# A change to a kernel

A Trainium2 kernel in Tile. Each change is traced through the code before it is run; then its result is given, and at the end why.

## The inputs

From the reference program:

~~~python
D_MODEL = 1024
BATCH = 1
SEQ = 256
DEPTH = 2
GRID_W = 64
CTX_LEN = 256
N_EVEN = (DEPTH + 1) // 2
N_ODD = DEPTH // 2
HEAD_DIM = 64
BLK = 128
A_HEADS = 4
A_DIM = 128
A_WIDTH = A_HEADS * A_DIM
A_CHUNK = 64
B_HEADS = 8
B_KV = 2
B_WIN = 128
C_HEADS = 8
C_KV = 2
D_HEADS = 8
NA_ROWS = 8
NA_COLS = 16
MIX_WIDTH = A_WIDTH + B_HEADS * HEAD_DIM
D_FF = 2816
ROPE_THETA = 10000.0
EPS = 1e-6
NEG = -1e30
EVEN_SPLITS = (A_WIDTH, A_WIDTH, A_WIDTH, A_WIDTH, 4 * A_HEADS, B_HEADS * HEAD_DIM, B_KV * HEAD_DIM, B_KV * HEAD_DIM)
ODD_SPLITS = (C_HEADS * HEAD_DIM, C_KV * HEAD_DIM, C_KV * HEAD_DIM, D_HEADS * HEAD_DIM, D_HEADS * HEAD_DIM, D_HEADS * HEAD_DIM)
EVEN_COLS = sum(EVEN_SPLITS)
ODD_COLS = sum(ODD_SPLITS)
f32 = jnp.float32
PLE_DIM = 256
BLOCK = 128
N_MIXERS = 3
LN_EPS = 1e-5
DEEPNORM_ALPHA = (2 * DEPTH) ** 0.25
DEEPNORM_BETA = (8 * DEPTH) ** -0.25
A_GROUPS = ((128, 1), (512, 4), (2048, 16))
A_HEADS_2 = D_MODEL // HEAD_DIM
B_KV_HEADS = 2
C_N_SEL = 16
def setup_inputs(seed=0):
    out = dict(first_inputs(seed))
    for name, value in second_inputs(seed + 1).items():
        if name != "x":
            out[name + "_2"] = value
    return out
def setup_inputs(seed=0):
    import zlib
    import numpy as np
    out = dict(_drawn_inputs(seed))
    spreads = {}
    factors = {'ada_b': 2.951,
     'norm_g': 8.0,
     'ffn_conv_b': 8.0,
     'mlstm_head_g': 8.0,
     'swa_qk_g': 8.0,
     'swa_sink': 8.0,
     'gqa_qk_g': 8.0,
     'na_qk_g': 8.0,
     'na_rpb': 8.0,
     'b_sinks_2': 8.0}
    for name, (base, spread) in spreads.items():
        noise = np.random.default_rng([zlib.crc32(name.encode()), seed]).standard_normal(out[name].shape)
        drawn = base * np.exp(spread * noise) if base else spread * noise
        out[name] = jnp.asarray(drawn.astype(out[name].dtype))
    for name, factor in factors.items():
        out[name] = (out[name] * factor).astype(out[name].dtype)
    return out
~~~

## The kernel

This version passes the check below. Parts that the changes do not touch are left out, as marked.

~~~python
from contextlib import ExitStack
import numpy as np
import concourse.bacc as _bacc
import concourse.bass as bass
import concourse.tile as _tile
from concourse import mybir
from concourse._compat import with_exitstack
F32 = mybir.dt.float32
F32R = mybir.dt.float32r
BF16 = mybir.dt.bfloat16
AF = mybir.ActivationFunctionType
ALU = mybir.AluOpType
# ... lines 13 to 30 left out
R_SWA = 0
R_GQA = 128
# ... lines 33 to 35 left out
R_N = 408
# ... lines 37 to 40 left out
T_AXC = 1280
T_AXS = 1408
# ... lines 43 to 58 left out
def _tables():
# ... lines 60 to 72 left out
    cs = np.cos(ang)
    sn = np.sin(ang) * sgn
    for b in range(2):
        t[:, T_AXC + 64 * b:T_AXC + 64 * b + 64] = cs[128 * b:128 * b + 128]
        t[:, T_AXS + 64 * b:T_AXS + 64 * b + 64] = sn[128 * b:128 * b + 128]
# ... lines 78 to 89 left out
    sn = np.concatenate([-np.sin(an), np.sin(an)], -1)
    for b in range(2):
        o = 64 * b
        t[:, T_NC + o:T_NC + o + 64] = cn[128 * b:128 * b + 128]
        t[:, T_NS + o:T_NS + o + 64] = sn[128 * b:128 * b + 128]
        t[:, T_PC + o:T_PC + o + 64] = cn[pm[128 * b:128 * b + 128]]
        t[:, T_PS + o:T_PS + o + 64] = sn[pm[128 * b:128 * b + 128]]
    c = 63 - i % 64
    st = np.clip(c - 8, 0, 48)
# ... lines 99 to 111 left out
def _plan():
    p = []
    def cols(name, c0, cn=256, k0=0, kn=8, kind="g"):
        p.append((kind, name, k0, kn, c0, cn))
    def ada(l, j, c):
        cols(("ada_w", l), 1024 * j + 256 * c, kind=("a", l, j, c))
    def adas(l, js):
        return [(l, j, c) for j in js for c in range(4)]
# ... lines 120 to 138 left out
    def spread(extra, start, tail=0):
        q = list(extra)
        body = p[start:]
        del p[start:]
        for x in body:
            p.append(x)
            if len(q) > tail:
                ada(*q.pop(0))
        while q:
            ada(*q.pop(0))
    e = ("even_w_in", 0)
    for c in range(4):
        ada(0, 1, c)
        ada(0, 0, c)
    n = len(p)
    for c0 in (2576, 2064, 2320, 512, 768, 0, 256, 1024, 1280):
        cols(e, c0)
    spread(adas(0, (2, 4)), n)
    n = len(p)
    wout(0, 1)
    cols(e, 1536)
    cols(e, 1792)
    wout(0, 0)
# ... lines 162 to 175 stand in the diff
        for g in range(3):
            for s in range(3):
                cols(a, 3072 * g + 1024 * s + 256 * hg)
        cols(a, 9216 + 256 * hg)
    for half in range(2):
        for n in range(2):
            cols(("a_w_out_2", 0), 512 * n, 512, 4 * half, 4)
    cols(("ple_w_proj_2", 0), 0, 1024, 0, 2)
    for n in range(4):
        cols(("ple_w_gate_2", 0), 256 * n)
    b = ("b_w_in_2", 0)
    cols(b, 1024)
    for hg in range(4):
        cols(b, 256 * hg)
        cols(b, 1280 + 256 * hg)
# ... lines 191 to 201 left out
class _K:
# ... lines 203 to 221 left out
    def nm(self, s):
        self.n += 1
        return f"{s}_{self.n}"
    def psum(self, tag, shape, bufs=None):
        kw = {} if bufs is None else {"bufs": bufs}
        n = int(np.prod(shape[1:]))
        t = self.ps.tile([128, 512], F32, tag=tag, name=self.nm(tag), **kw)
# ... lines 229 to 242 left out
    def e(self, *shape):
        n = int(np.prod(shape))
        v = self.tm.tile([128, 512], F32, tag="e", name=self.nm("e"))[:, 0:n]
# ... lines 246 to 252 left out
    def ptile(self, tag):
        return self.ap.tile([128, 512], F32, tag=tag, name=self.nm(tag))
    def small(self, shape, tag):
        return self.sm.tile(list(shape), F32, tag=tag, name=self.nm(tag))
    def wraw(self):
        t = self.raw_p.tile([128, 2048], F32, tag="raw", name=self.nm("raw"))
# ... lines 259 to 261 left out
    def split(self, raw, kn, cn):
# ... lines 263 to 265 left out
        hi = p.tile([128, 1024], F32R, tag="hi", name=self.nm("whi"))
        lo = p.tile([128, 1024], F32R, tag="lo", name=self.nm("wlo"))
        nc.scalar.copy(hi, raw)
        if self.pool_lo and self.ws % self.pool_lo == 0:
            nc.gpsimd.scalar_tensor_tensor(lo, raw, 1.0, hi.bitcast(F32), op0=ALU.mult, op1=ALU.subtract)
# ... lines 271 to 273 left out
    def prefetch(self, n):
        while len(self.ready) < n and self.wi < len(self.plan):
            kind, name, k0, kn, c0, cn = self.plan[self.wi]
            raw = self.wraw()
            if kind != "g":
                self.ready.append((kind, raw.rearrange("p (k c) -> p k c", k=kn)))
                continue
            W = []
            for x, (a, ka, b, cb) in enumerate(_subs(kn, cn)):
                W.append(self.split(raw[:, 1024 * x:1024 * x + 1024], ka, cb) + (a, ka, b, cb))
            self.ready.append((kind, W))
    def w(self):
        while True:
            self.prefetch(1)
            kind, W = self.ready.pop(0)
            self.prefetch(self.lookahead)
            if kind == "g":
                return W
            self.ada(kind, W)
    def flush_ada(self):
        while True:
# ... lines 295 to 297 left out
            kind, W = self.ready.pop(0)
            self.ada(kind, W)
    def mm_t(self, out, W, s, X, k0, first, last):
        nc = self.nc
        hi, lo, a, ka = W[0:4]
# ... lines 303 to 308 left out
    def gemm_t(self, W, X, n, evac, k0=0, parts=None, hooks=()):
        sl = lambda m: slice(128 * m, 128 * m + 128)
        parts = parts or [(0, n)]
        if W[0][2] != W[1][2]:
            ms = W[0][5] // 128
            accs = [self.pg(128, n) for _ in range(ms)]
            for i, (a, b) in enumerate(parts):
                Xp = [t[:, :, a:b] for t in X]
                for x in range(2):
                    for m in range(ms):
                        self.mm_t(accs[m][:, a:b], W[x], sl(m), Xp, k0, x == 0, x == 1)
                        if x and i == len(parts) - 1:
                            evac(m, accs[m])
        else:
            hooks = list(hooks)
            for i, (a, b) in enumerate(parts):
                Xp = [t[:, :, a:b] for t in X]
                for x in range(2):
                    for m in range(W[x][5] // 128):
                        acc = self.pg(128, n)
                        self.mm_t(acc[:, a:b], W[x], sl(m), Xp, k0, True, True)
                        if len(parts) > 1:
                            evac(W[x][4] // 128 + m, acc, a, b)
                        else:
                            evac(W[x][4] // 128 + m, acc)
# ... lines 334 to 337 left out
    def gemm_n(self, W, X, tb, out):
        nc = self.nc
        s = slice(tb * 128, tb * 128 + 128)
        for x in range(2):
            hi, lo, a, ka = W[x][0:4]
# ... lines 343 to 347 left out
    def constants(self):
# ... lines 349 to 360 left out
        nc.vector.tensor_scalar(th, th, 0.5, 0.5, op0=ALU.mult, op1=ALU.add)
# ... lines 362 to 368 left out
        self.mhalf = cst.tile([128, 8], F32, name="mhalf")
        nc.vector.memset(self.mhalf, -0.5)
        self.H = [cst.tile([128, KD, 512], F32R, name=f"H{i}") for i in range(2)]
        self.rows = cst.tile([128, R_N], F32, name="rows")
# ... lines 373 to 381 left out
    def ada(self, kind, raw):
        nc = self.nc
        _, l, j, c = kind
# ... lines 385 to 393 left out
        red = self.small([128, 2, 2], "adr")
        nc.vector.tensor_reduce(red, tp.rearrange("p q (g m) -> p q m g", g=4)[:, :, 0:2, :], axis=AX.X, op=ALU.add)
        o = self.mod[l][:, j, :, 2 * c:2 * c + 2].rearrange("p t q -> p q t")
        a0 = C_ADAB + 48 * l + 8 * j + 2 * c
        nc.vector.tensor_tensor(o, red, self.cols[:, a0:a0 + 2].unsqueeze(2).to_broadcast([128, 2, 2]), op=ALU.add)
        if j in (1, 4):
            g = C_NG + 16 * l + 8 * (j // 3) + 2 * c
            nc.vector.scalar_tensor_tensor(o, o, 1.0, self.cols[:, g:g + 2].unsqueeze(2).to_broadcast([128, 2, 2]),
                                           op0=ALU.add, op1=ALU.mult)
    def stat(self, n, tag="o"):
        return [self.psum(tag, (128, n), 1 if tag == "o" else 2), n, 0, None]
    def stat_add(self, st, src, square=True):
# ... lines 406 to 411 left out
        st[3] = sq
# ... lines 413 to 429 left out
    def stat_bcast(self, cs, nb):
        bc = self.pt(128, 128 * nb)
        for b in range(nb):
            self.nc.tensor.matmul(bc[:, 128 * b:128 * b + 128], cs[:, b:b + 1].to_broadcast([128, 128]), self.ident,
                                  start=True, stop=True)
        return bc
    def stat_rstd(self, st, eps):
        return self.stat_bcast(self.stat_pow(self.stat_col(st), eps, st[1] // 128), st[1] // 128)
    def stat_pow(self, col, eps, nb):
        nc = self.nc
        cs = self.small([128, nb], "ncol")
        nc.vector.tensor_scalar(cs, col, eps, None, op0=ALU.add)
        rs = self.small([128, nb], "nrs")
        nc.gpsimd.tensor_tensor(rs, cs, self.mhalf[:, 0:nb], op=ALU.pow)
        return rs
    def sumsq_bcast(self, src, n, eps, square=True, rstd=True):
        st = self.stat(n)
        for k in range(KD):
            self.stat_add(st, src(k), square)
        if rstd:
            return self.stat_rstd(st, eps)
        cs = self.small([128, n // 128], "ncol")
        self.nc.vector.tensor_copy(cs, self.stat_col(st))
        return self.stat_bcast(cs, n // 128)
    def stats(self, segs):
        return {t: self.stat(b - a, "s" if t else "o") for a, b, t in segs}
# ... lines 456 to 468 stand in the diff
        t0, t1 = segs[0][0], segs[-1][1]
        n = t1 - t0
        for k in ks:
            xr = self.e(n)
            nc.vector.tensor_mul(xr, self.xt[:, k, t0:t1], bc)
            fu = self.e(n)
            for a, b, t in segs:
                sl = slice(a - t0, b - t0)
                A = self.mod[l][:, 3 * w + 1, t, k:k + 1]
                B = self.mod[l][:, 3 * w, t, k:k + 1]
                nc.scalar.activation(H[0][:, k, h0 + a - t0:h0 + b - t0], xr[:, sl], AF.Identity, bias=B, scale=A)
                nc.gpsimd.tensor_scalar(fu[:, sl], xr[:, sl], A, B, op0=ALU.mult, op1=ALU.add)
            nc.vector.tensor_sub(H[1][:, k, h0:h0 + n], fu, H[0][:, k, h0:h0 + n].bitcast(F32))
    def hilo(self, hi, lo, src, scale=None):
        nc = self.nc
# ... lines 484 to 486 left out
        else:
            nc.scalar.activation(hi, src, AF.Copy if isinstance(scale, float) else AF.Identity, scale=scale)
            nc.vector.scalar_tensor_tensor(lo, src, scale, hi.bitcast(F32), op0=ALU.mult, op1=ALU.subtract)
# ... lines 490 to 493 left out
def _mlstm_gates(K, hp, pool, agw, H):
# ... lines 495 to 498 left out
    ws = [K.ptile("P") for _ in range(3)] + [K.ptile("PT") for _ in range(3)]
# ... lines 500 to 502 left out
    rst = [K.e(512) for _ in range(2)]
# ... lines 504 to 506 left out
    nc.vector.scalar_tensor_tensor(e1, f, -1.0, f, op0=ALU.mult, op1=ALU.max)
# ... lines 508 to 514 left out
    nc.vector.tensor_tensor_scan(F[a], rst[0][a], lf[a], 0.0, ALU.mult, ALU.add)
    nc.vector.tensor_tensor_scan(F[b, ::-1], rst[0][b, ::-1], lf[b, ::-1], 0.0, ALU.mult, ALU.add)
    nc.vector.tensor_sub(E, li, F)
    nc.vector.tensor_tensor_scan(ML[a], rst[1][a], E[a], NEG, ALU.add, ALU.max)
    nc.vector.tensor_tensor_scan(ML[b, ::-1], rst[1][b, ::-1], E[b, ::-1], NEG, ALU.add, ALU.max)
    C = hp.tile([36, 4], F32, name="Cc")
    nc.vector.memset(C, 0.0)
    order = ((0, 1, 2, 3), (1, 0, 3, 2))
    last = (lambda blk: 128 * blk + 127, lambda blk: 128 * blk)
    for d, r in ((0, a), (1, b)):
        o = order[d]
        for p in range(3):
            e = last[d](o[p])
            nc.vector.scalar_tensor_tensor(C[r, o[p + 1]:o[p + 1] + 1], ML[r, e:e + 1], C[r, o[p]:o[p] + 1],
                                           F[r, e:e + 1], op0=ALU.max, op1=ALU.add)
    v = lambda t: t.rearrange("p (b s) -> p b s", b=4)
    nc.vector.tensor_tensor(v(M), v(ML), C.unsqueeze(2).to_broadcast([36, 4, 128]), op=ALU.max)
# ... lines 532 to 535 left out
    for i in range(4):
        for j in range(i + 1, 4):
            pairs[i, j] = n
            for d, r in ((0, a), (1, b)):
                o = order[d]
                src = E[r, 128 * o[i]:128 * o[i] + 128] if j == i + 1 else EX[n - 1][r]
                e = last[d](o[j - 1])
                nc.vector.tensor_scalar(EX[n][r], src, F[r, e:e + 1], None, op0=ALU.add)
# ... lines 544 to 554 left out
    nc.vector.tensor_scalar(nid, idn, -1.0, None, op0=ALU.mult)
    return dict(M=M, cols=cols, pairs=pairs, order=order, nid=nid)
def _mlstm_head(K, pool, h, st, qT, kT, vN, tri):
    nc = K.nc
    W = {}
    PT = []
    offs = []
    ord_pos = [{blk: p for p, blk in enumerate(o)} for o in st["order"]]
    for d in range(2):
        r = h + 32 * d
        nm = K.pt(128, 512)
        nc.tensor.matmul(nm, st["nid"][:, r:r + 1].to_broadcast([36, 128]), st["M"], start=True, stop=True)
        md = K.e(512)
        nc.vector.tensor_tensor(md.rearrange("p (b s) -> p b s", b=4), nm.rearrange("p (b s) -> p b s", b=4),
                                tri[d].unsqueeze(1).to_broadcast([128, 4, 128]), op=ALU.add)
        pos = ord_pos[d]
        Wt = pool.tile([128, 1280], F32, tag="wt", name=K.nm("wt"), bufs=4)
        off = {}
        n = 0
        for i in range(4):
            for j in range(4):
# ... lines 576 to 579 left out
                src = md if i == j else nm
# ... lines 581 to 583 left out
        W[d] = Wt
        offs.append(off)
    for i in range(4):
        t0 = 0 if i < 2 else 256
        S = K.pscore(128, 512 - t0)
        nc.tensor.matmul(S, kT[:, h, 128 * i:128 * i + 128], qT[:, h, t0:512], start=True, stop=True)
        for d in range(2):
            js = [j for j in range(4) if (i, j) in offs[d]]
            runs = []
            for j in js:
                if runs and runs[-1][1] == j:
                    runs[-1][1] = j + 1
                else:
                    runs.append([j, j + 1])
            for j0, j1 in runs:
                o = offs[d][i, j0]
                w = W[d][:, o:o + 128 * (j1 - j0)]
                nc.vector.tensor_mul(w, S[:, 128 * j0 - t0:128 * j1 - t0], w)
    hn = pool.tile([128, 4, 128], F32, tag="hn", name=K.nm("hn"), bufs=2)
    ssq = K.small([128, 4], "hss")
    for j in range(4):
        o = K.pscore(128, 2, 129) if j % 2 else K.po(128, 2, 129)
        for d in range(2):
            iis = [i for i in range(4) if (i, j) in offs[d]]
            for x, i in enumerate(iis):
                f = offs[d][i, j]
                nc.tensor.matmul(o[:, d], W[d][:, f:f + 128], vN[:, i, h, :], start=(x == 0), stop=(x == len(iis) - 1))
        dn = K.small([128, 2], "dn")
        nc.vector.scalar_tensor_tensor(dn, o[:, :, 128], -1.0, st["cols"][:, 10 + j, h:h + 33:32], op0=ALU.mult,
                                       op1=ALU.max)
        nc.vector.tensor_tensor(dn, o[:, :, 128], dn, op=ALU.max)
        rc = K.small([128, 2], "drc")
        nc.vector.reciprocal(rc, dn)
        nc.scalar.activation(hn[:, j], o[:, 0, 0:128], AF.Identity, scale=rc[:, 0:1])
        nc.vector.scalar_tensor_tensor(hn[:, j], o[:, 1, 0:128], rc[:, 1:2], hn[:, j], op0=ALU.mult, op1=ALU.add)
        junk = pool.tile([128, 128], F32, tag="junk", name=K.nm("junk"), bufs=2)
        nc.scalar.activation(junk, hn[:, j], AF.Square, accum_out=ssq[:, j:j + 1])
    ms = K.small([128, 4], "hms")
    nc.vector.tensor_scalar(ms, ssq, 1.0 / 128.0, EPS, op0=ALU.mult, op1=ALU.add)
    rs = K.small([128, 4], "hrs")
    nc.gpsimd.tensor_tensor(rs, ms, K.mhalf[:, 0:4], op=ALU.pow)
    nc.vector.tensor_mul(hn, hn, rs.unsqueeze(2).to_broadcast([128, 4, 128]))
# ... lines 626 to 636 left out
def _score(K, out, q, k, stop=True):
    K.nc.tensor.matmul(out, q[0], k[0], start=True, stop=False)
    K.nc.tensor.matmul(out, q[1], k[1], start=False, stop=stop)
def _rms8(K, ps, n, mul=None):
# ... lines 641 to 643 left out
    ss = K.small([128, n], "qss")
    nc.vector.tensor_reduce(ss, sq, axis=AX.X, op=ALU.add)
    ms = K.small([128, n], "qms")
    if mul == "eighth":
        nc.vector.tensor_scalar(ms, ss, 64.0 * EPS, None, op0=ALU.add)
    else:
        nc.vector.tensor_scalar(ms, ss, 1.0 / 64.0, EPS, op0=ALU.mult, op1=ALU.add)
    return ms
def _pow(K, out, ms, n):
    K.nc.gpsimd.tensor_tensor(out, ms, K.mhalf[:, 0:n], op=ALU.pow)
# ... lines 654 to 658 left out
def _gain_tables(K, pool, g, cs, sn, name):
# ... lines 660 to 665 left out
    nc.vector.tensor_mul(C, cs, g.unsqueeze(1).to_broadcast([128, 2, 64]))
    nc.vector.tensor_mul(S, sn, gs.unsqueeze(1).to_broadcast([128, 2, 64]))
    return C, S
def _attn_pair(K, pr, nk, q, k, vv, ocol, scale=None, nscale=None, nsink=None, sink=None, masks=None, bias=None,
# ... lines 670 to 672 left out
    nb = K.small([128, 2], "nb")
    l = K.small([128, 2], "ls")
    rc = K.small([128, 2], "rc")
# ... lines 676 to 679 left out
    else:
        s2 = None
        S = [K.pscore(128, nk) for _ in range(2)]
# ... lines 683 to 692 left out
    if s2 is not None:
        nc.vector.tensor_reduce(nb, s2, axis=AX.X, op=ALU.max, negate=neg)
    else:
        for e in range(2):
            nc.vector.tensor_reduce(nb[:, e:e + 1], S[e], axis=AX.X, op=ALU.max, negate=neg)
    if scale is not None:
        nc.vector.tensor_mul(nb, nb, nscale)
    if nsink is not None:
        nc.vector.tensor_tensor(nb, nb, nsink, op=ALU.min)
    P = [K.ptile("P")[:, 0:nk] for _ in range(2)]
    for e in range(2):
        sc = 1.0 if scale is None else scale[:, e:e + 1]
        nc.scalar.activation(P[e], S[e], AF.Exp, bias=nb[:, e:e + 1], scale=sc, accum_out=l[:, e:e + 1])
    if nsink is not None:
        es = K.small([128, 2], "es")
        nc.vector.tensor_add(es, nb, sink)
# ... lines 709 to 713 left out
def _normalise(K, P, rc):
    nc = K.nc
    nc.vector.tensor_scalar(P[0], P[0], rc[:, 0:1], None, op0=ALU.mult)
    nc.gpsimd.tensor_scalar(P[1], P[1], rc[:, 1:2], 0.0, op0=ALU.mult, op1=ALU.add)
def _pv(K, P, kb, vv, ocol, ident):
# ... lines 719 to 727 left out
    else:
        PT = []
        for e in range(2):
            PT.append(K.ptile("PT")[:, 0:128 * kb].rearrange("p (b q) -> p b q", b=kb))
# ... lines 732 to 741 left out
def _layer0(K):
    nc, tc = K.nc, K.tc
    cols, rows = K.cols, K.rows
    segs = ((0, 256, 1), (256, 512, 0))
    with tc.tile_pool(name="h0", bufs=1) as hp, ExitStack() as es:
        H = K.H
        with tc.tile_pool(name="raw0", bufs=8) as rp:
# ... lines 749 to 757 left out
            nc.scalar.copy(bc, K.rstd(segs))
            K.lookahead = 0
            agw = K.split(agw, 8, 128)
            for c in range(5):
                if c < 4:
                    for _ in range(2):
                        K.ada(*K.ready.pop(0))
                if c:
                    K.modulate(0, 0, segs, H, bc, 0, (2 * c - 2, 2 * c - 1))
            K.lookahead = 1
            K.prefetch(1)
            nc.sync.dma_start(rows, K.aps["rows"].partition_broadcast(128))
        pool = es.enter_context(tc.tile_pool(name="l0", bufs=1))
        if K.stop == "h0":
            K.dump("h0", H[0].bitcast(F32)), K.dump("h0l", H[1].bitcast(F32))
            return
        kT = pool.tile([128, 4, 512], F32, name="kT")
        qT = pool.tile([128, 4, 512], F32, name="qT")
        mixb = [pool.tile([128, 4, 512], F32R, name=f"mixb{i}") for i in range(2)]
        with tc.tile_pool(name="att0", bufs=3) as ap, tc.tile_pool(name="swa", bufs=1) as sp:
            K.ap = ap
# ... lines 779 to 785 stand in the diff
            nc.gpsimd.tensor_copy(idb, K.ident)
            nsink = sp.tile([128, 8], F32, name="nsink")
            nc.vector.tensor_scalar(nsink, rows[:, R_SINK:R_SINK + 8], -1.0, None, op0=ALU.mult)
            for pr in range(4):
                o = K.po(128, 4, 128)
                kvh = pr // 2
                h2 = slice(2 * pr, 2 * pr + 2)
                for t in range(4):
                    nk = 256 if t < 2 else 512
                    masks = None if t < 2 else (((384, swm[0]),) if t == 2 else ((256, swm[1]),))
                    _attn_pair(K, pr, nk,
                               lambda e: [q["T"][e][:, pr, 128 * t:128 * t + 128]] * 2,
                               lambda e: [x[:, kvh, 0:nk] for x in kv["kT"]],
                               lambda e, b: kv["v"][:, b, 64 * kvh:64 * kvh + 64], o[:, t],
                               q["r"][:, t, h2], q["nr"][:, t, h2], nsink[:, h2],
                               rows[:, R_SINK + 2 * pr:R_SINK + 2 * pr + 2], masks, idm=idb)
                K.hilo(mixb[0][:, pr], mixb[1][:, pr], o.rearrange("p t q -> p (t q)"))
        for T, s in ((kT, 128.0 ** -0.5), (qT, 1.0)):
            for c in range(2):
                K.gemm_t(K.w(), H, 512, lambda m, g: nc.scalar.activation(T[:, 2 * c + m], g, AF.Copy, scale=s))
        with tc.tile_pool(name="mls", bufs=1) as mp:
            vN = mp.tile([128, 4, 4, 129], F32, name="vN")
            nc.gpsimd.memset(vN[:, :, :, 128:129], 1.0)
            for c in range(2):
                W = K.w()
                for t in range(2):
                    g = K.pg(128, 2, 256)
                    for b in range(2):
                        K.gemm_n(W, H, 2 * t + b, g[:, b])
# ... lines 815 to 818 left out
            for h in range(4):
                _mlstm_head(K, mp, h, st, qT, kT, vN, tri)
            hg2 = mp.tile([128, 4], F32, name="hg2")
            nc.vector.tensor_scalar(hg2, cols[:, C_HG:C_HG + 4], 0.5, None, op0=ALU.mult)
            _wout(K, 0, mixb, segs)
            def gate(h, g):
                ta = K.e(512)
                nc.scalar.activation(ta, g, AF.Tanh, scale=0.5)
                nc.vector.scalar_tensor_tensor(qT[:, h], ta, 1.0, qT[:, h], op0=ALU.add, op1=ALU.mult)
# ... lines 828 to 835 left out
            st = K.stats(segs)
            _wout(K, 0, mixa, segs, 0, ((256, 512), (0, 256)), st, K.norm(st[0], 0, 1, segs[1], 256))
# ... lines 838 to 841 left out
    return _ffn(K, 0, segs, st, K.stats)
# ... lines 843 to 852 left out
def _wout(K, l, mix, segs, k0=0, parts=None, st=None, hooks=()):
    nc = K.nc
    t0 = segs[0][0]
    def evac(m, g, lo=0, hi=512):
        for a, b, t in segs:
            if a - t0 < lo or b - t0 > hi:
                continue
            x = K.xt[:, m, a:b]
            nc.vector.scalar_tensor_tensor(x, g[:, a - t0:b - t0], K.mod[l][:, 2, t, m:m + 1], x, op0=ALU.mult,
                                           op1=ALU.add)
            if st:
                K.stat_add(st[t], x)
    for c in range(2):
        K.gemm_t(K.w(), mix, segs[-1][1] - t0, lambda m, g, *r: evac(4 * c + m, g, *r), k0, parts if c else None,
                 hooks if c else ())
def _ffn(K, l, segs, st, nxt=None):
    nc, tc, cols = K.nc, K.tc, K.cols
    t0, n = segs[0][0], segs[-1][1] - segs[0][0]
    ns = n // 256
    with tc.tile_pool(name=f"f{l}", bufs=1) as pool, tc.tile_pool(name=f"fw{l}", bufs=3) as wx:
        H = [h[:, :, t0:t0 + n] for h in K.H]
        split = len(segs) > 1
        for h in K.norm(st[segs[0][2]], l, 1, segs[0], t0):
# ... lines 876 to 879 left out
        nc.vector.tensor_scalar(hw[:, 0:3], cw[:, :, 22:44], 0.5, None, op0=ALU.mult)
        nc.vector.tensor_scalar(hw[:, 3], cb[:, 22:44], 0.5, None, op0=ALU.mult)
        def conv(g, w0, w1, w2, b):
# ... lines 883 to 886 left out
            nc.vector.scalar_tensor_tensor(yv[:, :, 1:], gv[:, :, :-1], w0, yv[:, :, 1:], op0=ALU.mult, op1=ALU.add)
            nc.vector.scalar_tensor_tensor(yv[:, :, :-1], gv[:, :, 1:], w2, yv[:, :, :-1], op0=ALU.mult, op1=ALU.add)
            return y
        parts = {}
        K.wx = wx
        def glu(f, Gh, Gl, fi, gate, val):
            th = K.e(n)
            nc.scalar.activation(th, gate, AF.Tanh, scale=0.5)
            nc.vector.scalar_tensor_tensor(gate, th, 1.0, gate, op0=ALU.add, op1=ALU.mult)
            nc.vector.tensor_mul(val, gate, val)
            K.hilo(Gh[:, fi], Gl[:, fi], val)
        def up(i):
            f0, fn = FPARTS[i]
            G = pool.tile([128, 2, 4, n], F32R, tag="G", name=K.nm("G"), bufs=2)
# ... lines 901 to 908 left out
                    val = conv(g, hw[:, 0, f:f + 1], hw[:, 1, f:f + 1], hw[:, 2, f:f + 1], hw[:, 3, f:f + 1])
                    glu(f, G[:, 0], G[:, 1], 2 * s + m, gates[m], val)
                first = ((256, 512), (0, 256)) if split and i == 0 and s == 0 else None
                K.gemm_t(K.w(), H, n, eg, 0, first)
                K.gemm_t(K.w(), H, n, ev)
        def down(i, st=None):
            fn = FPARTS[i][1]
            def evac(m, g, lo=0, hi=512):
                for a, b, t in segs:
                    if a - t0 < lo or b - t0 > hi:
                        continue
                    x = K.xt[:, m, a:b]
                    nc.vector.scalar_tensor_tensor(x, g[:, a - t0:b - t0], K.mod[l][:, 5, t, m:m + 1], x,
                                                   op0=ALU.mult, op1=ALU.add)
                    if st:
                        K.stat_add(st[t], x)
# ... lines 925 to 931 stand in the diff
                down(i - 1)
        K.lookahead = 0
        nst = nxt(segs) if nxt else None
        down(len(FPARTS) - 1, nst)
        K.lookahead = 1
        K.wx = None
# ... lines 938 to 950 stand in the diff
        nc.scalar.copy(v[:, 2 * t:2 * t + 2], ps[:, :, 128:256])
        kr = K.e(2, 2, 64)
        pk = ps[:, :, 0:128].rearrange("p b (h d) -> p b h d", h=2)
        nc.scalar.copy(kr, pk)
        k4 = kr.rearrange("p b h d -> p (b h) d")
        ms = _rms8(K, k4, 4)
        _pow(K, rk[:, t], ms, 4)
        rb = rk[:, t].unsqueeze(2).to_broadcast([128, 4, 64])
        nc.vector.tensor_mul(k4, k4, rb)
        out = K.e(2, 2, 2, 64)
        if t == 0:
            for x in range(2):
                nc.vector.tensor_mul(out[:, :, :, x], kr, g.unsqueeze(1).unsqueeze(1).to_broadcast([128, 2, 2, 64]))
        else:
            sw = K.e(2, 2, 64)
            vv = lambda t_: t_.rearrange("p b h (g x f) -> p (b h g) x f", x=2, f=16)
            nc.vector.tensor_copy(vv(sw)[:, :, ::-1, :], vv(kr))
            nc.vector.tensor_mul(kr, kr, C.unsqueeze(2).to_broadcast([128, 2, 2, 64]))
            nc.vector.tensor_mul(sw, sw, S.unsqueeze(2).to_broadcast([128, 2, 2, 64]))
            for x in range(2):
                nc.vector.tensor_add(out[:, :, :, x], kr, sw)
        tp = K.pt(128, 2, 2, 128)
        for b in range(2):
            for h in range(2):
                nc.tensor.transpose(tp[:, h, b], out[:, b, h].rearrange("p x d -> p (x d)"), K.ident)
        sl = slice(256 * t, 256 * t + 256)
        K.hilo(kT[0][:, :, sl], kT[1][:, :, sl], tp.rearrange("p h b q -> p h (b q)"))
    return dict(kT=kT, v=v)
def _q_gqa(K, pool, H, g, cs, sn, tbs):
    nc = K.nc
    C, S = _gain_tables(K, pool, g, cs, sn, K.nm("qg"))
    r = pool.tile([128, 4, 8], F32, name=K.nm("qr"))
    nr = pool.tile([128, 4, 8], F32, name=K.nm("qnr"))
    nt = 128 * (tbs[-1] + 2 - tbs[0])
    T = [pool.tile([128, 4, nt], F32R, name=K.nm("qT2")) for _ in range(2)]
    for c in range(2):
        W = K.w()
        for t0 in tbs:
            ps = K.pg(128, 2, 256)
            for b in range(2):
                K.gemm_n(W, H, t0 + b, ps[:, b])
            p8 = ps.rearrange("p b (h d) -> p (b h) d", d=64)
            p4 = ps.rearrange("p b (h d) -> p b h d", d=64)
            ms = _rms8(K, p8, 8, "eighth")
            hs = slice(4 * c, 4 * c + 4)
            rr = K.small([128, 8], "rr")
            _pow(K, rr, ms, 8)
            rv = rr.rearrange("p (b h) -> p b h", b=2)
            nc.vector.tensor_copy(r[:, t0:t0 + 2, hs], rv)
            nc.vector.tensor_scalar(nr[:, t0:t0 + 2, hs], rv, -1.0, None, op0=ALU.mult)
            q = K.e(2, 256)
            q4 = q.rearrange("p b (h d) -> p b h d", d=64)
            if t0 == 0:
                nc.vector.tensor_mul(q.rearrange("p b (h d) -> p (b h) d", d=64), p8,
                                     g.unsqueeze(1).to_broadcast([128, 8, 64]))
            else:
                sw = _swap(K, ps.rearrange("p b c -> p (b c)"), 8, 16)
                s4 = sw.rearrange("p (b h d) -> p b h d", b=2, d=64)
                bc = lambda t_: t_.unsqueeze(2).to_broadcast([128, 2, 4, 64])
                nc.vector.tensor_mul(q4, p4, bc(C))
                nc.vector.tensor_mul(s4, s4, bc(S))
                nc.vector.tensor_add(q4, q4, s4)
            tp = K.pt(128, 2, 2, 128)
            for b in range(2):
                for x in range(2):
                    nc.tensor.transpose(tp[:, x, b], q[:, b, 128 * x:128 * x + 128], K.ident)
            o = 128 * (t0 - tbs[0])
            _stack_q(K, [x[:, 2 * c:2 * c + 2, o:o + 256] for x in T], tp.rearrange("p x b q -> p x (b q)"))
    return dict(T=T, r=r, nr=nr)
def _layer1(K, st):
    nc, tc, rows = K.nc, K.tc, K.rows
    segs = ((0, 256, 1), (256, 512, 0))
    lat = ((256, 512, 0),)
    with tc.tile_pool(name="l1", bufs=1) as pool, \
            tc.tile_pool(name="att1", bufs=3) as ap:
        K.ap = ap
        H = K.H
        for h in K.norm(st[1], 1, 0, segs[0], 0):
            h()
        axc = K.table(T_AXC, 128, pool, "axc1").rearrange("p (b d) -> p b d", b=2)
        axs = K.table(T_AXS, 128, pool, "axs1").rearrange("p (b d) -> p b d", b=2)
        J = K.table(T_J, 128, pool, "J")
        nam = K.table(T_NAM, 64, pool, "nam")
        rp = K.aps["rpb"]
        def load_bias(t):
            nb = pool.tile([128, 8, 4, 64], F32, tag="nab", name=K.nm("nab"))
            for r in range(2):
                for kr in range(4):
                    src = bass.AP(rp.tensor, rp.offset + (2 * t + r + kr + 4) * 31 - 48, [[1, 64], [465, 8], [1, 64]])
                    nc.sync.dma_start(nb[64 * r:64 * r + 64, :, kr], src)
            v = nb.rearrange("p h k c -> p (h k) c")
# ... lines 1042 to 1048 stand in the diff
            o = K.po(128, 2, 128)
            kvh = pr // 2
            h2 = slice(2 * pr, 2 * pr + 2)
            for t in range(2):
                _attn_pair(K, pr, 512,
                           lambda e: [q["T"][e][:, pr, 128 * t:128 * t + 128]] * 2,
                           lambda e: [x[:, kvh] for x in kv["kT"]],
                           lambda e, b: kv["v"][:, b, 64 * kvh:64 * kvh + 64], o[:, t],
                           q["r"][:, 2 + t, h2], q["nr"][:, 2 + t, h2])
            K.hilo(mix[0][:, pr], mix[1][:, pr], o.rearrange("p t q -> p (t q)"))
        kg = pool.tile([128, 64], F32, name="nkg")
        nc.vector.tensor_mul(kg, rows[:, R_NA:R_NA + 64], rows[:, R_NA + 64:R_NA + 128])
        kT = [pool.tile([128, 4, 512], F32R, name=f"nkT{i}") for i in range(2)]
        qT = [pool.tile([128, 8, 256], F32R, name=f"nqT{i}") for i in range(2)]
        for kind in range(3):
            for c in range(2):
                W = K.w()
                for t in ((0, 1) if kind < 2 else (1,)):
                    ps = K.pg(128, 2, 256)
                    for b in range(2):
                        K.gemm_n(W, H, 2 * t + b, ps[:, b])
# ... lines 1070 to 1075 left out
                    ms = _rms8(K, p8, 8, "eighth" if kind == 2 else None)
                    rr = K.small([128, 8], "rr")
                    _pow(K, rr, ms, 8)
                    if kind == 0:
                        x = K.e(2, 256)
                        x8 = x.rearrange("p b (h d) -> p (b h) d", d=64)
                        nc.vector.tensor_mul(x8, p8, rr.unsqueeze(2).to_broadcast([128, 8, 64]))
                        nc.vector.tensor_mul(x8, x8, kg.unsqueeze(1).to_broadcast([128, 8, 64]))
                        tp = K.pt(128, 2, 2, 128)
                        for b in range(2):
                            for y in range(2):
                                nc.tensor.transpose(tp[:, y, b], x[:, b, 128 * y:128 * y + 128], K.ident)
                        _stack_q(K, [y[:, 2 * c:2 * c + 2, 256 * t:256 * t + 256] for y in kT],
                                 tp.rearrange("p x b q -> p x (b q)"))
                        continue
                    r4 = rr.rearrange("p (b h) -> p b h", b=2)
                    def wr(o, hs):
                        for z in range(2):
                            nc.vector.tensor_tensor(o[:, :, :, z], p4[:, :, hs],
                                                    r4[:, :, hs].unsqueeze(3).to_broadcast([128, 2, 2, 64]),
                                                    op=ALU.mult)
                    _stack_k(K, [y[:, 4 * c:4 * c + 4] for y in qT], wr, J)
        for t in range(2):
            if t:
                nb.append(load_bias(1))
            for pr in range(4):
                o = K.po(128, 1, 128)
                _attn_pair(K, pr, 512,
                           lambda e: [x[:, 2 * pr + e, 128 * t:128 * t + 128] for x in qT],
                           lambda e: [kT[e][:, pr]] * 2,
                           lambda e, b: K.xt[:, 2 * b + pr // 2, 128 * (pr % 2) + 64 * e:128 * (pr % 2) + 64 * e + 64],
                           o[:, 0], bias=lambda e: (256, nb[t][:, 2 * pr + e].rearrange("p k c -> p (k c)")),
                           ident=J)
                sl = slice(128 - 128 * t, 256 - 128 * t)
                K.hilo(mix[0][:, 4 + pr, sl], mix[1][:, 4 + pr, sl], o[:, 0])
        if K.stop == "mix1":
            K.dump("mix1", mix[0].bitcast(F32)), K.dump("mix1l", mix[1].bitcast(F32))
            return
        _wout(K, 1, mix, lat)
        st = K.stats(lat)
        _wout(K, 1, mix, lat, 4, None, st)
        K.flush_ada()
    _ffn(K, 1, lat, st)
def _stack_k(K, dst, write, perm=None):
# ... lines 1120 to 1129 left out
def _ln_gate(K, i, y, x1, X1, pool, dst):
# ... lines 1131 to 1135 left out
    for k in range(KD):
# ... lines 1137 to 1140 left out
        nc.gpsimd.tensor_scalar(x1[:, k], y[:, k], g, b, op0=ALU.mult, op1=ALU.add)
        nc.vector.tensor_sub(X1[1][:, k], x1[:, k], X1[0][:, k].bitcast(F32))
    pp = _ple_proj(K, pool, i)
    def evac(m, g):
        th = K.e(256)
        nc.scalar.activation(th, g, AF.Tanh, scale=0.5)
        nc.vector.scalar_tensor_tensor(th, th, 1.0, pp[:, m], op0=ALU.add, op1=ALU.mult)
# ... lines 1148 to 1150 left out
def _rope2(K, ps, C, S, parts=False):
# ... lines 1152 to 1156 left out
    bc = lambda t_: t_.unsqueeze(2).to_broadcast([128, 2, 4, 64])
# ... lines 1158 to 1163 left out
def _tables2(K, pool, oc, os_, scale, name):
    nc = K.nc
    r = []
    for o, n in ((oc, "c"), (os_, "s")):
        t = K.table(o, 128, pool, name + n, bufs=1)
        q = pool.tile([128, 128], F32, name=name + n + "q", bufs=1)
        nc.vector.tensor_scalar(q, t, scale, None, op0=ALU.mult)
        r.append((q.rearrange("p (b d) -> p b d", b=2), t.rearrange("p (b d) -> p b d", b=2)))
# ... lines 1172 to 1179 left out
def _silu2(K, W, H, dst):
    nc = K.nc
    def evac(m, g):
        th = K.e(256)
        nc.scalar.activation(th, g, AF.Tanh, scale=0.5)
        nc.vector.scalar_tensor_tensor(dst[:, m], th, 1.0, g, op0=ALU.add, op1=ALU.mult)
    K.gemm_t(W, H, 256, evac)
# ... lines 1187 to 1190 left out
def _wout2(K, mix, x, y):
    nc = K.nc
    def evac(half, m, g):
        if half == 0:
            nc.vector.scalar_tensor_tensor(y[:, m], x[:, m], ALPHA, g, op0=ALU.mult, op1=ALU.add)
# ... lines 1196 to 1200 left out
def _block2a(K):
    nc, tc = K.nc, K.tc
    with tc.tile_pool(name="a2", bufs=1) as pool, tc.tile_pool(name="aw", bufs=2) as wx, ExitStack() as es:
        K.wx = wx
        qp = es.enter_context(tc.tile_pool(name="a2q", bufs=2))
        K.ap = es.enter_context(tc.tile_pool(name="att2", bufs=3))
        xp = pool.tile([128, KD, 256], F32, name="xp")
        H = [h[:, :, 0:256] for h in K.H]
        for k in range(KD):
            src = K.xt[:, k, 256:512].rearrange("p (c b a) -> p a b c", a=4, b=4)
            nc.gpsimd.tensor_scalar(xp[:, k].rearrange("p (a b c) -> p a b c", a=4, b=4), src, 1.0, 0.0,
                                    op0=ALU.mult, op1=ALU.add)
# ... lines 1213 to 1217 left out
        def gemms(hg):
            qT = [qp.tile([128, 2, 256], F32, tag=f"qTa{i}", name=K.nm("qTa"), bufs=1) for i in range(2)]
            kT = [qp.tile([128, 2, 256], F32, tag=f"kTa{i}", name=K.nm("kTa"), bufs=1) for i in range(2)]
            qS = [qp.tile([128, 2, 256], F32R, tag=f"qS{i}", name=K.nm("qS")) for i in range(2)]
            kS = [qp.tile([128, 4, 256], F32R, tag=f"kS{i}", name=K.nm("kS")) for i in range(2)]
            v = [qp.tile([128, 2, 256], F32, tag=f"va{i}", name=K.nm("va"), bufs=1 if i else 2) for i in range(3)]
            for g in range(3):
                for s in range(3):
                    W = K.w()
                    ps = K.pg(128, 2, 256)
                    for b in range(2):
                        K.gemm_n(W, H, b, ps[:, b])
                    if s == 2:
                        nc.scalar.activation(v[g], ps, AF.Copy, scale=0.5)
                    else:
                        q, q2 = _rope2(K, ps, cq if s == 0 else ck, sq if s == 0 else sk, g == 0 and s == 1)
                        if g:
                            _tpose4(K, (qT if s == 0 else kT)[g - 1], q)
                        elif s:
                            def wr(o, hs):
                                for z in range(2):
                                    nc.vector.tensor_add(o[:, :, :, z], q[:, :, hs], q2[:, :, hs])
# ... lines 1240 to 1248 left out
            return qT, kT, qS, kS, v
        def attn(hg, qT, kT, qS, kS, v):
            for pr in range(2):
                o = K.po(128, 2, 128)
                for t in range(2):
                    P = [K.ptile("P") for _ in range(2)]
                    nb = K.small([128, 2], "nb")
                    l = K.small([128, 2], "ls")
                    rc = K.small([128, 2], "rc")
                    for e in range(2):
# ... lines 1259 to 1262 left out
                        for g in range(2):
                            nc.tensor.matmul(S[:, 256 + 128 * g:384 + 128 * g], qT[g][r, pr, ts], kT[g][r, pr, ts],
                                             start=True, stop=True)
                        Sm = K.e(512)
                        nc.vector.tensor_tensor_reduce(Sm, S, mk[:, t], 1.0, 3e38, ALU.add, ALU.min, nb[:, e:e + 1])
                        nc.scalar.activation(P[e], Sm, AF.Exp, bias=nb[:, e:e + 1], scale=-1.0,
# ... lines 1269 to 1274 left out
                kt = 2 * hg + pr
                _gated(K, o.rearrange("p t q -> p (t q)"), zs[:, kt], mx[0][:, kt], mx[1][:, kt])
# ... lines 1277 to 1283 left out
        K.wx = None
        pool2 = es.enter_context(tc.tile_pool(name="a2b", bufs=1))
        _wout2(K, mx, xp, y)
        _ln_gate(K, 0, y, xp, H, pool2,
                 lambda m, a, b: nc.vector.tensor_tensor(
                     K.xt[:, m, 256:512].rearrange("p (c b a) -> p a b c", a=4, b=4),
                     a.rearrange("p (a b c) -> p a b c", a=4, b=4),
                     b.rearrange("p (a b c) -> p a b c", a=4, b=4), op=ALU.add))
    K.dump("x2a", K.xt)
def _block2b(K):
    nc, tc, rows = K.nc, K.tc, K.rows
    with tc.tile_pool(name="b2", bufs=1) as pool, tc.tile_pool(name="b2q", bufs=2) as qp, \
            tc.tile_pool(name="att3", bufs=4) as ap, tc.tile_pool(name="bw", bufs=2) as wx:
        K.ap = ap
        K.wx = wx
        H = [h[:, :, 256:512] for h in K.H]
# ... lines 1300 to 1308 left out
        nc.vector.tensor_scalar(nsink, rows[:, R_BSINK:R_BSINK + 16], -1.0, None, op0=ALU.mult)
        zs = pool.tile([128, KD, 256], F32, name="zsb")
        mx = [h[:, :, 0:256] for h in K.H]
        W = K.w()
        ps = K.pg(128, 2, 256)
        for b in range(2):
            K.gemm_n(W, H, b, ps[:, b])
# ... lines 1316 to 1322 left out
        bc = lambda t_: t_.unsqueeze(2).to_broadcast([128, 2, 2, 64])
# ... lines 1324 to 1328 left out
        kT = [pool.tile([128, 2, 256], F32R, name=f"kTb{i}") for i in range(2)]
# ... lines 1330 to 1333 left out
        K.hilo(kT[0], kT[1], tp.rearrange("p h b q -> p h (b q)"))
        def gemms(hg):
            ps = K.pg(128, 2, 256)
            W = K.w()
            for b in range(2):
                K.gemm_n(W, H, b, ps[:, b])
            q, _ = _rope2(K, ps, cq, sq)
            qT = [qp.tile([128, 2, 256], F32R, tag=f"qTb{i}", name=K.nm("qTb")) for i in range(2)]
# ... lines 1342 to 1348 left out
        def attn(hg, qT):
            for pr in range(2):
                o = K.po(128, 2, 128)
                kt = 2 * hg + pr
                kvh = kt // 4
                h2 = slice(2 * kt, 2 * kt + 2)
                for t in range(2):
                    nk = 128 + 128 * t
                    _attn_pair(K, pr, nk,
                               lambda e: [qT[e][:, pr, 128 * t:128 * t + 128]] * 2,
                               lambda e: [x[:, kvh, 0:nk] for x in kT],
                               lambda e, b: v[:, b, 64 * kvh:64 * kvh + 64], o[:, t],
                               nsink=nsink[:, h2], sink=rows[:, R_BSINK + 2 * kt:R_BSINK + 2 * kt + 2],
                               masks=((0, m0),) if t == 0 else ((0, m1),), idm=idb)
                _gated(K, o.rearrange("p t q -> p (t q)"), zs[:, kt], mx[0][:, kt], mx[1][:, kt])
# ... lines 1364 to 1377 left out
def kernel_body(ctx: ExitStack, tc: _tile.TileContext, aps, out, stop=None, dbg=None):
    K = _K(ctx, tc, aps, out, stop, dbg)
    K.constants()
    st = None
    for name, f in (("l0", _layer0), ("l1", lambda K: _layer1(K, st)), ("a", _block2a), ("b", _block2b)):
        r = f(K)
        st = r if name == "l0" else None
        if stop in (name, "h0", "mix0", "xm0", "mix1") and (stop == name or stop[-1] == name[-1]):
# ... lines 1386 to 1388 left out
def _layout(i):
    i = {k: np.asarray(v) for k, v in i.items()}
    out = {}
    kt = lambda a: np.ascontiguousarray(a.reshape(-1, 128, a.shape[-1]).transpose(1, 0, 2))
    x = np.concatenate([i["ctx"][0], i["x"][0]], 0)
    out["xt"] = kt(np.ascontiguousarray(x.T))
    out["ct"] = kt(np.stack([i["c"][0], i["c_ctx"]], -1))
# ... lines 1396 to 1402 left out
    out["agw"] = kt(agw)
# ... lines 1404 to 1406 left out
    out["rows"] = np.concatenate([i[n].reshape(-1) for n in ("swa_qk_g", "gqa_qk_g", "na_qk_g", "swa_sink",
# ... lines 1408 to 1411 left out
    out["p"] = np.stack([kt(np.ascontiguousarray(p[l].T)) for l in range(2)])
# ... lines 1413 to 1435 left out
~~~

## The check

Each version is built for the chip and then run in the instruction-level simulator with its race detector on. The run must end, and the outputs must be finite and agree with the reference within bounds. A version can fail by a data race, a semaphore race, a deadlock, NaN or inf, wrong values, a read of memory that it has not written, or a refusal by the build. The simulator fills memory that was never written with NaN and refuses most reads of bytes that still belong to an earlier tile. Tile gives a tile its slot at its first write; tiles of one tag take their slots in the order in which the code first writes them, while other ready work may be reordered; a deadlock over slots is found when the kernel is built.

## Change 1, to the kernel above

~~~diff
--- before.py
+++ after.py
@@ -162,14 +162,14 @@
     spread(adas(0, (3,)) + adas(0, (5,)), n, 2)
     n = len(p)
     ffn(0)
-    spread(adas(1, (1, 0, 2, 4, 3)), n, 2)
+    spread(adas(1, (1, 0)), n, 2)
     o = ("odd_w_in", 0)
+    n = len(p)
     for c0 in (512, 0, 256, 1280, 1536, 1792, 2048, 768, 1024):
         cols(o, c0)
-    n = len(p)
     wout(1, 0)
     wout(1, 1)
-    spread(adas(1, (5,)), n, 2)
+    spread(adas(1, (2, 4, 3, 5)), n, 4)
     ffn(1)
     a = ("a_w_in_2", 0)
     for hg in range(4):
@@ -456,13 +456,13 @@
     def rstd(self, segs):
         t0, t1 = segs[0][0], segs[-1][1]
         return self.sumsq_bcast(lambda k: self.xt[:, k, t0:t1], t1 - t0, EPS)
-    def norm(self, st, l, w, seg, h0):
+    def norm(self, st, l, w, seg, h0, pad=0):
         v = {}
         nb = st[1] // 128
         return [lambda: self.stat_flush(st),
                 lambda: v.update(c=self.stat_col(st)),
                 lambda: v.update(r=self.stat_pow(v["c"], EPS, nb)),
-                lambda: v.update(b=self.stat_bcast(v["r"], nb)),
+                lambda: v.update(b=self.stat_bcast(v["r"], nb))] + [lambda: None] * pad + [
                 lambda: self.modulate(l, w, (seg,), self.H, v["b"], h0)]
     def modulate(self, l, w, segs, H, bc, h0=0, ks=range(KD)):
         nc = self.nc
@@ -779,7 +779,7 @@
             st = _mlstm_gates(K, hp, pool, agw, H)
             axc = K.table(T_AXC, 128, sp, "axc").rearrange("p (b d) -> p b d", b=2)
             axs = K.table(T_AXS, 128, sp, "axs").rearrange("p (b d) -> p b d", b=2)
-            kv = _kv_gqa(K, sp, K.w(), H, rows[:, R_SWA + 64:R_SWA + 128], axc, axs, 4)
+            kv = _kv_gqa(K, sp, K.w(), H, rows[:, R_SWA + 64:R_SWA + 128], axc, axs, (0, 1))
             q = _q_gqa(K, sp, H, rows[:, R_SWA:R_SWA + 64], axc, axs, (0, 2))
             swm = [K.table(o, 128, sp, n, BF16) for o, n in ((T_SW1, "sw1"), (T_SW2, "sw2"))]
             idb = hp.tile([128, 128], BF16, name="idb")
@@ -925,7 +925,7 @@
             cuts = ((256, 512), (0, 256)) if split and fn < 4 else None
             for c in range(2 if fn == 4 else 1):
                 K.gemm_t(K.w(), parts[i], n, lambda m, g, *r: evac(4 * c + m, g, *r), 0, cuts,
-                         K.norm(st[0], l + 1, 0, segs[1], 256) if st else ())
+                         K.norm(st[0], l + 1, 0, segs[1], 256, 3) if st else ())
         for i in range(len(FPARTS)):
             up(i)
             if i:
@@ -938,13 +938,13 @@
         K.flush_ada()
     K.dump(f"x{l}", K.xt)
     return nst
-def _kv_gqa(K, pool, W, H, g, cs, sn, ntb):
+def _kv_gqa(K, pool, W, H, g, cs, sn, order):
     nc = K.nc
     C, S = _gain_tables(K, pool, g, cs, sn, K.nm("kg"))
     v = pool.tile([128, 4, 128], F32, name=K.nm("v"))
     kT = [pool.tile([128, 2, 512], F32R, name=K.nm("kT2")) for _ in range(2)]
     rk = pool.tile([128, 2, 4], F32, name=K.nm("rk"))
-    for t in range(2):
+    for t in order:
         ps = K.pg(128, 2, 256)
         for b in range(2):
             K.gemm_n(W, H, 2 * t + b, ps[:, b])
@@ -1042,7 +1042,7 @@
             nc.gpsimd.tensor_tensor(v, v, nam.unsqueeze(1).to_broadcast([128, 32, 64]), op=ALU.add)
             return nb
         nb = [load_bias(0)]
-        kv = _kv_gqa(K, pool, K.w(), H, rows[:, R_GQA + 64:R_GQA + 128], axc, axs, 4)
+        kv = _kv_gqa(K, pool, K.w(), H, rows[:, R_GQA + 64:R_GQA + 128], axc, axs, (1, 0))
         q = _q_gqa(K, pool, H, rows[:, R_GQA:R_GQA + 64], axc, axs, (2,))
         mix = [pool.tile([128, KD, 256], F32R, name=f"mix1{i}") for i in range(2)]
         for pr in range(4):
~~~

### Trace

**Step 1. The diff, hunk by hunk.**
- `_plan`: the extras spread through `ffn(0)` shrink from 20 (`j` = 1,0,2,4,3) to 8 (`j` = 1,0). `n` is now taken before the `odd_w_in` columns. The extras spread over those columns and the two `wout` become `j` = 2,4,3,5 with tail 4. This alters when columns of `K.mod[1]` are written.
- `norm`: a `pad` argument puts `pad` empty hooks in front of the `modulate` hook.
- `_layer0`: `_kv_gqa(..., (0, 1))`, the former order.
- `_ffn.down`: `norm(..., 3)`, so 8 hooks instead of 5.
- `_kv_gqa`: `for t in order`. It touches `ps`, the `e` tiles, `rk[:, t]`, `v` and `kT` slices.
- `_layer1`: order `(1, 0)`.

**Step 2. What `spread` builds for `ffn(0)`.**
`adas(1, (1, 0))` yields (1,1,0), (1,1,1), (1,1,2), (1,1,3), (1,0,0), (1,0,1), (1,0,2), (1,0,3). With `tail` = 2 the loop does `p.append(x)`, then `if len(q) > tail: ada(*q.pop(0))`.
- Body entry 1: q is 8, pop (1,1,0), leaving 7.
- Body entry 4: pop (1,1,3), leaving 4.
- Body entry 5: pop (1,0,0), leaving 3.
- Body entry 6: pop (1,0,1), leaving 2.
- Body entry 7 to the last: 2 > 2 is false, nothing is popped.
- `while q` then appends (1,0,2) and (1,0,3) behind the last weight of `ffn(0)`.

Before the change the list held 20 entries, and its last two were (1,3,2) and (1,3,3). The body has D_FF/256 = 11 column groups with two up-weights each, 22 entries plus the down-weights, so 18 pops fitted and all of `j` = 1 and 0 came early.

**Step 3. When are those two tail entries executed?**
An `ada` entry runs only in `w()`, while it looks for the next "g" entry, or in `flush_ada`. The final `down` runs under `K.lookahead = 0`. Its last `K.w()` does `prefetch(1)`, pops the last "g" entry, calls `prefetch(0)` and returns. (1,0,2) and (1,0,3) sit behind that entry, so `w()` does not reach them. They next run at `K.flush_ada()` near the end of `_ffn`, after `down(len(FPARTS) - 1, nst)` has returned.

**Step 4. What do they write?**
`o = self.mod[l][:, j, :, 2 * c:2 * c + 2]` with l=1, j=0. For c=2 this is k = 4,5 and for c=3 it is k = 6,7, in both `t` positions. Each (l, j, c) occurs once in the plan, so no earlier `ada` writes those columns.

**Step 5. Who reads `mod[1][:, 0]` and when?**
The last `down` passes `K.norm(st[0], l + 1, 0, segs[1], 256, 3)` as hooks to `gemm_t`. The final hook is `self.modulate(l, w, (seg,), ...)` with l=1, w=0 and the default `ks=range(KD)`, so k = 0..7. It reads `A = self.mod[l][:, 3 * w + 1, t, k:k + 1]`, which is j=1, and `B = self.mod[l][:, 3 * w, t, k:k + 1]`, which is j=0.
- k=0: A from (1,1,0), B from (1,0,0), both executed.
- k=3: B from (1,0,1), executed.
- k=4: B from (1,0,2), not executed.
- k=7: B from (1,0,3), not executed.

**Step 6. Could the hooks run after `flush_ada`?**
The lines of `gemm_t` that call them are left out. `hooks = list(hooks)` is a local copy and `down` keeps no reference to the list, so the closures can only be called inside that `gemm_t`, ahead of `flush_ada`. `_layer1` itself calls only `K.norm(st[1], ...)` for segment 0; the half at 256 has no other producer for this norm. The pad does not help: with a two-block last part, a 1024-column weight gives 8 `m` trips in the second cut, and 8 hooks put `modulate` at the last of them, still inside.

Tile derives dependencies from the traced order. The read is traced before the write, so the later `ada` is held behind the read and cannot supply it. This is not a race.

**Step 7. Could those bytes hold something already?**
The allocation of `mod` is in left-out lines. `ada` overwrites `o` with a `tensor_tensor` and needs no initial value, so nothing printed fills it. `activation(..., bias=B)` and the Pool `tensor_scalar` with `B` at k=4 therefore read unwritten SBUF, which is NaN in the simulator.

**Step 8. The second spread.**
The body is 9 odd columns plus two `wout`, each consumed by two `K.w()` calls: 13 entries. Of 16 extras, 12 pop with tail 4: `j`=2 after entries 1 to 4, `j`=4 after 5 to 8, `j`=3 after 9 to 12. The first `_wout(K, 1, ...)` needs `j`=2 and takes entry 10, so it is ready. `j`=5 lies at the end and runs in `K.flush_ada()` before `_ffn(K, 1, ...)`, whose norm needs 4 and 3. This part holds.

**Step 9. `_kv_gqa` order.**
With `(1, 0)`, each trip writes its own `v[:, 2*t:2*t+2]`, `rk[:, t]` and `kT[..., 256*t:...]`, and `K.w()` is called once outside the loop. `if t == 0` tests the value, not the trip. `C` and `S` are made before the loop. Both halves are written before `_attn_pair` reads them.

**Step 10. Weighing.**
The early read of `mod[1][:, 0, 0, 4:8]` is certain on every schedule. The other hunks trace clean. The forecast is a read of never-written memory in `modulate` for layer 1, met at the end of layer 0's feed-forward. Only an unseen fill of `mod` would turn it into wrong values.

Verdict before the run: it reads memory that it has not written, or goes out of bounds (chance of passing: 4 in 100).

### Result

The version read memory that it had not written, or went out of bounds.

~~~text
RuntimeError: Attempt to read data for sbuf tensor mod1_97 (id: 19) accessed memory that's uninitialized
~~~

## Trying a fix

Steps 2 to 7 found it: `mod1_97` is the `K.mod[1]` tile, whose `j` = 0 columns 4 to 7 wait for (1,0,2) and (1,0,3), left behind by tail 2. The hook reads them first. Dropping that tail places all eight extras inside `ffn(0)`.

~~~diff
--- before.py
+++ after.py
@@ -163,5 +163,5 @@
     n = len(p)
     ffn(0)
-    spread(adas(1, (1, 0)), n, 2)
+    spread(adas(1, (1, 0)), n)
     o = ("odd_w_in", 0)
     n = len(p)
~~~

With tail 0, the eight extras follow body entries 1 to 8, so every scale and shift column of layer 1 is written before the last `down` reads it. The version before the change ran 18 extras in the same stretch, so the ring use there is no heavier. The second spread still supplies `j` = 2 before its use. What remains is a fault in left-out lines, such as the calling of the padded hooks, which the first error could have hidden. Chance of passing: 88 in 100.

The patched version passed the check.

The patched version passed, so with tail 0 every read of the shift columns finds them written; it was not run on a chip. The patch cures the order and keeps the change's shorter list and pad. "Every scale and shift column of layer 1" is too wide: only `j` = 1 and 0 come early, while `j` = 4 and 3 stay in the second spread. No hunk was tested alone.

## Why change 1 failed

A plan entry kept behind the last weight of `ffn(0)` runs only at `K.flush_ada()`, so it must not supply what the last `down`, its hooks included, reads. The rule comes from the plan and consumption order. Before the change, the list of 20 protected these lines: tail 2 left only `j` = 3 behind.

A chip would be harmed too (not run): by the code, the later write comes after the read, so leftover bytes would serve as the shift for half of the k tiles of that segment.

The trace in hindsight. The forecast was right. Steps 3 and 5 decided it and hold for these entries.

One sentence of step 3 is false as worded: an `ada` entry does not run only in `w()` or `flush_ada`, since `_layer0` also calls `K.ada(*K.ready.pop(0))` directly. That call takes entries at the head of the plan, so the finding for (1,0,2) and (1,0,3) stands. Recounted: 8 extras with tail 2 give 6 pops and leave 2, and with tail 0 give 8 pops; 20 gave 18; the second spread has 9 + 4 = 13 entries and 12 pops of 16.

Steps 2 and 6 lean on left-out lines: the body of `ffn`, the hook calls in `gemm_t` and the 1024-column last weight. Step 7 left a fill of `mod` open; the failing run settles that the bytes read had none. Steps 8 and 9, which found the second spread and the order `(1, 0)` clean, agree with the pass of the patched version, which keeps both.

To carry over. When a plan moves extra loads between spreads that keep a tail behind the last weight, list which entries form the new tail and check that none supplies anything, in a hook or elsewhere, that is read before the flush.
